# A change to a kernel

A Trainium2 kernel in Tile for eight cores. Each change is traced through the code before it is run; then its result is given, and at the end why.

## The inputs

From the reference program:

~~~python
D_MODEL = 2048
BATCH = 1
SEQ = 512
DEPTH = 2
CHUNK = 64
N_META = 16
D_A = D_MODEL // 2
CONV_WIDTH = 31
H_B = 8
DH_B = D_MODEL // (2 * H_B)
D_C = D_MODEL // 8
H_IDX = 16
D_IDX = 64
TOPK_MAX = 256
Q_BLOCK = 128
N_BUCKETS = 32
MAX_DISTANCE = 128
D_MIX_EVEN = D_A + H_B * DH_B
EVEN_SPLITS = (D_A, D_A, D_A, H_B * DH_B, D_C, H_B * DH_B, H_IDX * D_IDX, D_IDX, H_IDX)
P_EVEN = sum(EVEN_SPLITS)
H_C = 16
DK_C = D_MODEL // H_C
DV_C = D_MODEL // H_C
D_REC = H_C * DK_C
N_EVEN = (DEPTH + 1) // 2
N_ODD = DEPTH // 2
RMS_EPS = 1e-6
LN_EPS = 1e-5
NEG_INF = -1e30
kernel_name = 'chunk_causal_hybrid_conv_dsa_hgrn2'
_drawn_inputs = setup_float32
def setup_float32(seed: int = 0) -> dict:
    key = jax.random.key(0)
    ks = jax.random.split(key, 20)
    nrm = lambda k, shape, s: jax.random.normal(k, shape, jnp.float32) * s
    return {
        'x': nrm(ks[0], (BATCH, SEQ, D_MODEL), 1.0),
        'meta_tokens': nrm(ks[1], (N_META, D_MODEL), 1.0),
        'norm_gain': 1.0 + nrm(ks[2], (DEPTH, D_MODEL), 0.02),
        'final_norm_gain': 1.0 + nrm(ks[3], (D_MODEL,), 0.02),
        'rel_bias_table': nrm(ks[4], (N_BUCKETS, H_B), 0.5),
        'w_in_even': nrm(ks[5], (N_EVEN, D_MODEL, P_EVEN), D_MODEL ** -0.5),
        'conv_w': nrm(ks[6], (N_EVEN, CONV_WIDTH, D_A), CONV_WIDTH ** -0.5),
        'conv_b': nrm(ks[7], (N_EVEN, D_A), 0.01),
        'conv_ln_gain': 1.0 + nrm(ks[8], (N_EVEN, D_A), 0.02),
        'conv_ln_bias': nrm(ks[9], (N_EVEN, D_A), 0.01),
        'kv_norm_gain': 1.0 + nrm(ks[10], (N_EVEN, D_C), 0.02),
        'w_uk': nrm(ks[11], (N_EVEN, H_B, D_C, DH_B), D_C ** -0.5),
        'w_uv': nrm(ks[12], (N_EVEN, H_B, D_C, DH_B), D_C ** -0.5),
        'w_out_even': nrm(ks[13], (N_EVEN, D_MIX_EVEN, D_MODEL), D_MIX_EVEN ** -0.5),
        'w_in_odd': nrm(ks[14], (N_ODD, D_MODEL, 4 * D_REC), D_MODEL ** -0.5),
        'lb_logits': nrm(ks[15], (DEPTH, D_REC), 0.1),
        'rec_norm_gain': 1.0 + nrm(ks[16], (N_ODD, D_REC), 0.02),
        'w_out_odd': nrm(ks[17], (N_ODD, D_REC, D_MODEL), D_REC ** -0.5),
    }
def setup_float32(seed=0):
    import zlib
    import numpy as np
    out = dict(_drawn_inputs(seed))
    spreads = {}
    factors = {'norm_gain': 2.893,
     'final_norm_gain': 8.64,
     'conv_b': 8.0,
     'conv_ln_gain': 31.73,
     'conv_ln_bias': 58.231,
     'kv_norm_gain': 8.0,
     'lb_logits': 8.0,
     'rec_norm_gain': 25.773}
    for name, (base, spread) in spreads.items():
        noise = np.random.default_rng([zlib.crc32(name.encode()), seed]).standard_normal(out[name].shape)
        drawn = base * np.exp(spread * noise) if base else spread * noise
        out[name] = __import__('jax').numpy.asarray(drawn.astype(out[name].dtype))
    for name, factor in factors.items():
        out[name] = (out[name] * factor).astype(out[name].dtype)
    return out
def setup_inputs():
    return {k: jnp.asarray(v).astype(jnp.bfloat16) for k, v in setup_float32(0).items()}
~~~

## The kernel

This version passes the check below. Parts that the changes do not touch are left out, as marked.

~~~python
import math
import ml_dtypes
import numpy as np
import concourse.bass as bass
from concourse import mybir
BF = mybir.dt.bfloat16
F32 = mybir.dt.float32
ALU = mybir.AluOpType
ACT = mybir.ActivationFunctionType
AX = mybir.AxisListType
T = 528
D = 2048
# ... lines 13 to 43 left out
class _Consts:
# ... lines 45 to 48 left out
    def add(self, name, a):
# ... lines 50 to 56 left out
def _consts():
    b = _Consts()
    b.add("id", np.eye(128, dtype=np.float32))
    b.add("ones", np.ones((128, 128), np.float32))
    rel = np.arange(VLEN) - 527
    oh = (np.arange(32)[:, None] == _bucket(rel)[None, :]).astype(np.float32)
    b.add("onehot", oh)
# ... lines 64 to 66 left out
    b.add("causal", np.concatenate([caus[:, :264], caus[:, 264:]], 0))
# ... lines 68 to 72 left out
    b.add("sel0", np.concatenate([sel, 0 * sel], 0))
    b.add("sel1", np.concatenate([0 * sel, sel], 0))
    s = np.arange(128)[:, None]
    t = np.arange(128)[None, :]
    for L in (64, 32, 16):
        b.add(f"lv{L}", ((s // (2 * L) == t // (2 * L)) & (s % (2 * L) < L) & (t % (2 * L) >= L)).astype(np.float32))
    b.add("leaf", ((s // 16 == t // 16) & (s <= t)).astype(np.float32))
    f = _Consts()
    f.add("id", np.eye(128, dtype=np.float32))
    f.add("ones", np.ones((128, 128), np.float32))
# ... lines 83 to 86 left out
    f.add("selab", sa.reshape(66, 256))
# ... lines 88 to 92 left out
    f.add("fold", fold.reshape(128, 256))
    f.add("swap", np.roll(np.eye(128, dtype=np.float32), 64, axis=0))
    return b, f
def kernel(tc, ins, outs):
    nc = tc.nc
    G = [list(range(8))]
    pid = nc.partition_id()
    V, S, P, PE = nc.vector, nc.scalar, nc.gpsimd, nc.tensor
# ... lines 101 to 116 left out
    def gather(cc_pool_dst, src, pat):
        with tc.collective(replica_groups=G, shared_outs=[cc_pool_dst], sems=1) as cc:
            inc = cc.remote_dma_broadcast_einops(cc_pool_dst, src, remote_sem=cc.sems[0], repeat=pat)
            cc.wait_inc(cc.sems[0], inc, acquire=[cc_pool_dst])
    def a2a(dst, src):
        with tc.collective(replica_groups=G, shared_outs=[dst], sems=1) as cc:
            inc = cc.remote_dma_broadcast_einops(dst, src, remote_sem=cc.sems[0], rearrange="R p S f -> S p R f")
            cc.wait_inc(cc.sems[0], inc, acquire=[dst])
    per = tc.sbuf_pool(name="per", bufs=1)
    per_p = per.__enter__()
    ar_cm = tc.sbuf_pool(name="arena", bufs=1)
    ar = ar_cm.__enter__()
    def A(name, shape, dt, off):
        return ar.tile(shape, dt, name=name, offset=off)
    psw_cm = tc.psum_pool(name="psw", bufs=2)
    psw = psw_cm.__enter__()
    pso_cm = tc.psum_pool(name="pso", bufs=4)
    pso = pso_cm.__enter__()
    def wide():
        return psw.tile([128, 2, 512], F32, name="wide", tag="wide")
    def one():
        return pso.tile([128, 512], F32, name="one", tag="one")
    def oneb():
        return pso.tile([128, 1024], BF, name="oneb", tag="one")
    cbt = per_p.tile([128, cb.n], BF, name="cbt")
    cft = per_p.tile([128, cf.n], F32, name="cft")
    def B(name, rows=None, lo=0, hi=None):
        o, r, n = cb.at[name]
        return cbt[: (rows or r), o + lo : o + (n if hi is None else hi)]
    def F(name, rows=None, lo=0, hi=None):
        o, r, n = cf.at[name]
        return cft[: (rows or r), o + lo : o + (n if hi is None else hi)]
    mh = per_p.tile([128, 8], F32, name="mh")
    pv = per_p.tile([128, 64], F32, name="pv")
    wout1 = per_p.tile([128, 16, 256], BF, name="wout1")
    win2 = [None] * 4
    h = per_p.tile([128, 2, T], F32, name="h")
    rh1 = per_p.tile([128, T], F32, name="rh1")
    rs1 = per_p.tile([128, 8], F32, name="rs1")
    hg = [per_p.tile([128, 2, n], BF, name=f"hg{i}") for i, (_, n) in enumerate(HALF)]
    def rstd_cols(ss, n, scale, eps, pool, nm, eng=None):
        v = pool.tile([128, 8], F32, name=nm + "_v")
        r = pool.tile([128, 8], F32, name=nm + "_r")
        (eng or V).tensor_scalar(v[:, :n], ss, scale, eps, ALU.mult, ALU.add)
        P.tensor_tensor(r[:, :n], v[:, :n], mh[:, :n], ALU.pow)
        return r
    def diag_rows(o, r, rows, pool, nm):
        dg_ = pool.tile([128, 128], F32, name=f"{nm}_dg", bufs=2)
        V.tensor_scalar(dg_[:rows, :rows], F("id", rows, hi=rows), r, None, ALU.mult)
        PE.matmul(o, F("ones", rows), dg_[:rows, :rows], start=True, stop=True)
    def diag_all(o16, o512, r, off, nm):
        dd = A(f"{nm}_dd", [128, 5, 128], F32, off)
        V.tensor_tensor(
            dd[:], F("id").unsqueeze(1).to_broadcast([128, 5, 128]), r.unsqueeze(2).to_broadcast([128, 5, 128]), ALU.mult
        )
        PE.matmul(o512, F("ones"), dd[:, 1:5], start=True, stop=True)
        PE.matmul(o16, F("ones", 16), dd[:16, 0, :16], start=True, stop=True)
    man = tc.manual_schedule()
    man.__enter__()
    with tc.sbuf_pool(name="l0", bufs=1) as l0:
        warm = l0.tile([1, 8], F32, name="warm")
        sso = l0.tile([128, 8], F32, name="sso")
        ub = l0.tile([128, 30 + T], BF, name="ub")
        V.memset(warm[:], 0.0)
        V.memset(sso[:], 1.0)
        V.memset(ub[:, 0:30], 0.0)
        P.memset(mh[:], -0.5)
# ... lines 184 to 190 stand in the diff
        nc.scalar.dma_start(out=prow0[:], in_=g0[0].rearrange("(k p) -> k p", p=128))
# ... lines 192 to 198 stand in the diff
        prm("cb", ins["conv_b"][:, :], 1)
        prm("lng", ins["conv_ln_gain"][:, :], 1)
        prm("lnb", ins["conv_ln_bias"][:, :], 1)
        def pc(name, i=0):
            return pv[:, NP[name] + i : NP[name] + i + 1]
        xt = [A(f"xt{n}", [128, D], BF, 4096 * n) for n in range(4)]
        mt = A("mt", [16, D], BF, 20864)
        wqi = A("wqi", [128, 16, 128], BF, 41856)
# ... lines 207 to 217 left out
                dma(out=wqi[:], in_=w1v[:, :, bass.ds(pid * 128 + 5376, 128)])
        dma(out=mt[:], in_=meta[:, :])
        dma(out=wkw[:], in_=w1v[:, :, 6400:6480])
        dma(out=cft[:], in_=cf_dram[:])
        wm = A("wm", [128, 5, 16, 128], BF, 112256)
        def load_wm(si):
            base = (0, 1024, 3072, 4352, 2048)[si]
            dma(out=wm[:, si], in_=w1v[:, :, bass.ds(pid * 128 + base, 128)])
# ... lines 226 to 231 stand in the diff
        for half in range(2):
            pt = oneb()
            for k in range(8):
                PE.transpose(pt[:, 66 * k : 66 * k + 66], xo[:, 128 * (8 * half + k) : 128 * (8 * half + k) + 128], B("id", 66, hi=66))
            V.tensor_copy(xoT[:, 8 * half : 8 * half + 8].rearrange("p a b -> p (a b)"), pt[:, :528])
        rso = rstd_cols(sso[:, 0:1], 1, 1.0 / D, 1e-6, l0, "rso")
        xT = A("xT", [128, 16, T], BF, 62336)
        def xtrans(n):
            if n < 4:
                for half in range(2):
                    pt = oneb()
                    for k in range(8):
                        kk = 8 * half + k
                        PE.transpose(pt[:, 128 * k : 128 * k + 128], xt[n][:, 128 * kk : 128 * kk + 128], B("id"))
                    dst = xT[:, 8 * half : 8 * half + 8, 16 + 128 * n : 144 + 128 * n]
                    srcv = pt[:].rearrange("p (a b) -> p a b", b=128)
                    if half == 0:
                        S.copy(dst, srcv)
                    else:
                        V.tensor_copy(dst, srcv)
            else:
                pt = oneb()
                for k in range(16):
                    PE.transpose(pt[:, 16 * k : 16 * k + 16], mt[:, 128 * k : 128 * k + 128], B("id", 16, hi=16))
                V.tensor_copy(xT[:, :, 0:16], pt[:, :256].rearrange("p (a b) -> p a b", b=16))
        gb_ = pv[:, 0:16].unsqueeze(2)
        def hilo(src, n, nm, o1, o2):
            prod = A(nm + "_pr", [128, 16, n], F32, o1)
            hl = A(nm + "_hl", [128, 2, 16, n], BF, o2)
            gb = gb_.to_broadcast([128, 16, n])
            def hi(q):
                ks_ = slice(8 * q, 8 * q + 8)
                V.tensor_tensor(prod[:, ks_], src[:, ks_], gb[:, ks_], ALU.mult)
                S.copy(hl[:, 0, ks_], prod[:, ks_])
            def lo(q):
                ks_ = slice(8 * q, 8 * q + 8)
                V.tensor_tensor(hl[:, 1, ks_], prod[:, ks_], hl[:, 0, ks_], ALU.subtract)
# ... lines 269 to 285 stand in the diff
        load_wm(0)
        load_wm(1)
        prm("lb", ins["lb_logits"].rearrange("a (k p) -> (a k) p", p=128), 4, nc.sync)
# ... lines 289 to 295 stand in the diff
        xtrans(2)
        lo(0)
        lo(1)
        xtrans(3)
        xtrans(4)
        pq = one()
# ... lines 302 to 311 stand in the diff
            F("id", 66, hi=66).unsqueeze(1).to_broadcast([66, 8, 66]),
# ... lines 313 to 330 stand in the diff
        kw = l0.tile([66, 80], F32, name="kw")
        kw0 = l0.tile([66, 80], F32, name="kw0")
        kn = l0.tile([66, 64], F32, name="kn")
# ... lines 334 to 344 stand in the diff
        V.tensor_tensor(khl[:, 1], kn[:].unsqueeze(1).to_broadcast([66, 2, 64]), khl[:, 0], ALU.subtract)
# ... lines 346 to 364 stand in the diff
        wab = l0.tile([128, 8], F32, name="wab")
        V.tensor_scalar(wsg[:], pw[:, :8], 0.0, 2.0, ALU.is_ge, ALU.mult)
# ... lines 367 to 399 stand in the diff
        wc = A("wc", [128, 16, 256], BF, 104064)
        dma(out=wc[:], in_=w1v[:, :, 4096:4352])
        load_wm(2)
        wuk = l0.tile([128, 2, 128], BF, name="wuk")
        dma(out=wuk[:], in_=ins["w_uk"][0][0].rearrange("(a p) d -> p a d", p=128))
        load_wm(3)
        load_wm(4)
        wuv = l0.tile([128, 8, 2, 128], BF, name="wuv")
        for hh in range(8):
            dma(out=wuv[:, hh], in_=ins["w_uv"][0][hh].rearrange("(a p) d -> p a d", p=128))
        dma(out=wout1[:], in_=ins["w_out_even"][0].rearrange("(k p) n -> p k n", p=128))
        for si, off in ((1, 62336), (0, 70528), (2, 41856), (3, 50048)):
            win2[si] = A(f"win2{si}", [128, 16, 256], BF, off)
# ... lines 413 to 431 stand in the diff
        kv = kall[:].rearrange("p r (a j) -> p r a j", a=2)
        acc = [A(f"acc{i}", [128, T], F32, 8192 + 2112 * i) for i in range(2)]
        for p in range(8):
            sp = wide()
            for half in range(2):
                o = sp[:, half, :264]
                rs = slice(4 * half, 4 * half + 4)
                PE.matmul(o, qbd[:, p, 0], kv[:, rs, 0], start=True, stop=False)
                PE.matmul(o, qbd[:, p, 1], kv[:, rs, 0], start=False, stop=False)
                PE.matmul(o, qbd[:, p, 0], kv[:, rs, 1], start=False, stop=True)
            rl = A(f"rl{p}", [128, T], F32, 12416 + 2112 * (p % 2))
            S.activation(v2(rl[:]), sp[:, :, :264], ACT.Relu, scale=wab[:, p : p + 1])
            if p == 0:
# ... lines 445 to 458 stand in the diff
                sc[:, :264],
                F("fold", lo=128 * half, hi=128 * half + 128),
                acc[1][:, 264 * half : 264 * half + 264],
# ... lines 462 to 471 stand in the diff
            for it in range(lo, hi):
                a = work[it % 2] if it else score
                b_ = work[(it + 1) % 2]
                V.max(out=m8[:, 8 * it : 8 * it + 8], in_=a[:])
                if it < 15:
                    V.match_replace(out=b_[:], in_to_replace=m8[:, 8 * it : 8 * it + 8], in_values=a[:], imm_value=MARK)
        topk_rounds(0, 3)
        V.scalar_tensor_tensor(ub[:, 30:], th[:], 1.0, tv[:], ALU.add, ALU.mult)
# ... lines 480 to 486 left out
        P.memset(ssc[:], 1.0)
        S.activation(craw[:], pcl[:66, :256], ACT.Copy, scale=rso[:66, 0:1])
        S.activation(junk2[:, :256], craw[:], ACT.Square, accum_out=ssc[:66, 0:1])
        rsc = rstd_cols(ssc[:, 0:1], 1, 1.0 / 256, 1e-6, l0, "rsc", P)
        cn = l0.tile([66, 256], BF, name="cn")
        S.activation(cn[:], craw[:], ACT.Copy, scale=rsc[:66, 0:1])
        pb0, pb1 = one(), one()
        PE.matmul(pb0[:8, :512], tab[:], B("onehot", hi=512), start=True, stop=True)
        PE.matmul(pb1[:8, : VLEN - 512], tab[:], B("onehot", lo=512), start=True, stop=True)
        vt = l0.tile([8, VLEN], BF, name="vt")
        S.copy(vt[:, :512], pb0[:8, :512])
        S.copy(vt[:, 512:], pb1[:8, : VLEN - 512])
# ... lines 499 to 509 left out
        pcv = wide()
        def conv_half(half):
            for i in range(31):
                PE.matmul(pcv[:, half, :264], dg[:, i], ub[:, i + 264 * half : i + 264 * half + 264], start=(i == 0), stop=(i == 30))
        conv_half(0)
        pct = oneb()
        cmine = l0.tile([128, 132], BF, name="cmine")
        for a in range(2):
            PE.transpose(pct[:, 66 * a : 66 * a + 66], cn[:, 128 * a : 128 * a + 128], B("id", 66, hi=66))
        for a in range(2):
            S.activation(cmine[:, 66 * a : 66 * a + 66], pct[:, 66 * a : 66 * a + 66], ACT.Copy, scale=pc("kvg", a))
        call = l0.tile([128, 8, 132], BF, name="call")
        with tc.collective(replica_groups=G, shared_outs=[call[:]], sems=1) as cc:
            inc = cc.remote_dma_broadcast_einops(call[:], cmine[:], remote_sem=cc.sems[0], repeat="R p f -> S p R f")
            for b in range(4):
                P.tensor_copy(bias[b][:], bst[b][:, bass.ds(7 - pid, WB[b])])
            P.tensor_copy(biasm[:], bstm[:, bass.ds(7 - pid, 16)])
            cc.wait_inc(cc.sems[0], inc, acquire=[call[:]])
        cT = A("cT", [128, 2, T], BF, 8192)
        cv = call[:].rearrange("p r (a j) -> p a j r", a=2)
        for a in range(2):
            S.copy(cT[:, a].rearrange("p (j r) -> p j r", r=8), cv[:, a])
        conv_half(1)
        uc = l0.tile([128, T], BF, name="uc")
        uq = l0.tile([128, T], BF, name="uq")
        S.activation(v2(uc[:]), pcv[:, :, :264], ACT.Identity, bias=pc("cb"))
        S.activation(uq[:], uc[:], ACT.Square)
        pq_ = project(2, (0,))
        pst = one()
        stt = l0.tile([128, 10], F32, name="stt")
        P.memset(stt[:], 0.0)
        for n in range(5):
            rows, t0 = (16, 0) if n == 0 else (128, 16 + 128 * (n - 1))
            PE.matmul(pst[:rows, n : n + 1], uc[:, t0 : t0 + rows], B("ones", hi=1), start=True, stop=True)
            PE.matmul(pst[:rows, 5 + n : 6 + n], uq[:, t0 : t0 + rows], B("ones", hi=1), start=True, stop=True)
        S.copy(stt[:, 1:5], pst[:, 1:5])
        S.copy(stt[:, 6:10], pst[:, 6:10])
        S.copy(stt[:16, 0:1], pst[:16, 0:1])
        S.copy(stt[:16, 5:6], pst[:16, 5:6])
        sta = l0.tile([128, 8, 10], F32, name="sta")
        gather(sta[:], stt[:], "R p f -> S p R f")
        def norm_stats():
            sts = l0.tile([128, 10], F32, name="sts")
            V.tensor_reduce(sts[:], sta[:].rearrange("p r n -> p n r"), AX.X, ALU.add)
# ... lines 554 to 556 left out
            V.tensor_tensor(mu2[:], sts[:, 5:10], mu2[:], ALU.subtract)
            V.tensor_scalar(mu2[:], mu2[:], 0.0, None, ALU.max)
            return sts, rstd_cols(mu2[:], 5, 1.0, 1e-5, l0, "rln")
        lnx = l0.tile([128, T], F32, name="lnx", tag="tf32", bufs=2)
        lns = l0.tile([128, T], BF, name="lns")
        amine = l0.tile([128, T], BF, name="amine")
        aall = A("aall", [128, 8, T], BF, 79232)
        def norm_apply(sts, rln):
# ... lines 565 to 569 left out
            for t0, n_, pa_, pb_ in ((16, 512, pr2[:], pm2[:]), (0, 16, p16[:, :16], p16[:, 16:32])):
                tsl = slice(t0, t0 + n_)
                V.tensor_tensor(lnx[:, tsl], uc[:, tsl], pa_, ALU.mult)
                V.tensor_tensor(lnx[:, tsl], lnx[:, tsl], pb_, ALU.subtract)
            V.tensor_scalar(lnx[:], lnx[:], pc("lng"), pc("lnb"), ALU.mult, ALU.add)
            S.activation(lns[:], lnx[:], ACT.Tanh, scale=0.5)
            V.scalar_tensor_tensor(lns[:], lns[:], 1.0, lnx[:], ALU.add, ALU.mult)
        def amine_():
            V.scalar_tensor_tensor(amine[:], lns[:], 0.25, ga[:], ALU.mult, ALU.mult)
        nst = norm_stats()
        sw = one()
        PE.matmul(sw[:, :128], F("swap"), m8[:], start=True, stop=True)
        thr = l0.tile([128, 1], F32, name="thr")
        cand = l0.tile([128, 128], F32, name="cand")
        V.tensor_tensor(cand[:, 0:127], m8[:, 0:127], sw[:, 126::-1], ALU.min)
        V.tensor_tensor(cand[:, 127:128], m8[:, 127:128], sw[:, 127:128], ALU.max)
        V.tensor_reduce(thr[:], cand[:], AX.X, ALU.max)
        nm = l0.tile([128, 264], BF, name="nm")
# ... lines 588 to 594 stand in the diff
            PE.transpose(puk[:, 128 * a : 128 * a + 128], wuk[:, a], B("id"))
        wukT = l0.tile([128, 256], BF, name="wukT")
        S.activation(wukT[:], puk[:, :256], ACT.Copy, scale=128 ** -0.5)
        def to_send(dst, ps, fn):
            for half in range(2):
                S.activation(
                    dst[:, :, 33 * half : 33 * half + 33], ps[:, half, :264].rearrange("p (j r) -> p r j", r=8), fn
                )
        for a in range(2):
            pl = wide()
            for half in range(2):
                PE.matmul(
                    pl[:, half, :264], wukT[:, 128 * a : 128 * a + 128], qT[:, 264 * half : 264 * half + 264], start=True, stop=True
                )
            to_send(gsend[:, :, a], pl, ACT.Copy)
        qlat = A("qlat", [128, 8, 132], BF, 24032)
        a2a(qlat[:], gsend[:].rearrange("p a b c -> p a (b c)"))
        cs = A("cs", [128, 5, 256], BF, 10304)
        for n in range(5):
            rows = min(128, T - 128 * n)
            pt = oneb()
            for a in range(2):
                PE.transpose(pt[:rows, 128 * a : 128 * a + 128], cT[:, a, 128 * n : 128 * n + rows], B("id"))
            S.copy(cs[:rows, n], pt[:rows, :256])
        norm_apply(*nst)
        P.tensor_copy(win2[0][:, 0, 0:1], qlat[:, 0, 0:1])
# ... lines 621 to 627 stand in the diff
        load_win(3)
        wout2 = A("wout2", [128, 16, 256], BF, 30208)
        grv = qlat[:].rearrange("p h (a j) -> p h a j", a=2)
        qpk = A("qpk", [128, 2, 5, 128], BF, 38400)
        for a in range(2):
            V.tensor_copy(
                qpk[:, a, 0:4].rearrange("p b (h j) -> p b h j", h=8), grv[:, :, a, 2:66].rearrange("p h (b j) -> p b h j", b=4)
            )
            V.tensor_copy(qpk[:, a, 4, 0:16].rearrange("p (h j) -> p h j", h=8), grv[:, :, a, 0:2])
# ... lines 637 to 640 left out
        def att_qk(b, bank):
            rows, W, bs = geom(b)
            pieces = [(0, W)] if W <= 512 else [(0, 264), (264, 264)]
            for i, (s0, w) in enumerate(pieces):
# ... lines 645 to 647 left out
                PE.matmul(o, B("id", rows, hi=rows), bs[:rows, s0 : s0 + w], start=False, stop=(b < 0))
            pend[b] = (bank, pieces)
        def att_mask(b):
            rows, W, bs = geom(b)
            bank, pieces = pend[b]
            for i, (s0, w) in enumerate(pieces) if b >= 0 else ():
                for hf in range(2):
                    PE.matmul(
                        bank[:rows, i, :w].rearrange("p (j r) -> p j r", r=8)[:, :, 4 * hf : 4 * hf + 4],
                        B(f"sel{hf}", lo=128 * b, hi=128 * b + 128),
# ... lines 658 to 663 left out
            mx = l0.tile([128, 1], F32, name="mx", bufs=3)
            V.tensor_reduce(mx[:rows], lv, AX.XY, ALU.max, negate=True)
            pr = l0.tile([128, W], BF, name=f"pr{b}")
            sm = l0.tile([128, 1], F32, name="sm", bufs=5)
# ... lines 668 to 671 left out
        def att_scale(b):
            rows, W, pr, sm = pend[b]
            rr = l0.tile([128, 1], F32, name="rr", bufs=2)
            V.reciprocal(rr[:rows], sm[:rows])
            V.tensor_scalar(pr[:rows, :W], pr[:rows, :W], rr[:rows], None, ALU.mult)
        def att_t(b):
            rows, W, pr, sm = pend[b]
            ns = (W + 127) // 128
            pt = oneb()
            for n in range(ns):
                w = min(128, W - 128 * n)
                PE.transpose(pt[:w, 128 * n : 128 * n + rows], pr[:rows, 128 * n : 128 * n + w], B("id", rows, hi=rows))
            pT = l0.tile([128, 5, 128], BF, name="pT", bufs=5)
            if ns > 1:
                S.copy(pT[:, : ns - 1, :rows], pt[:, : 128 * (ns - 1)].rearrange("p (a b) -> p a b", b=128)[:, :, :rows])
# ... lines 687 to 717 left out
            V.tensor_tensor(
                bmine[i][:], pbo[:, : 8 * nj].rearrange("p (h j) -> p h j", h=8), gbr[:, :, j0 : j0 + nj], ALU.mult
            )
        def att_send(i):
            gather(ball[i][:], bmine[i][:].rearrange("p a b -> p (a b)"), "R p f -> S p R f")
        ga = l0.tile([128, T], BF, name="ga")
        tga = l0.tile([128, T], BF, name="tga")
        gate_o = [None]
# ... lines 726 to 734 stand in the diff
        att_qk(0, bw0[:, 0:1])
        att_qk(1, b1[:].unsqueeze(1))
        att_qk(2, b2[:].unsqueeze(1))
        att_qk(3, bw1[:])
        att_mask(-1)
        att_mask(0)
        att_mask(1)
        att_mask(2)
# ... lines 743 to 748 left out
        V.tensor_tensor(lbd[:], pv[:, NP["lb"] : NP["lb"] + 2], pv[:, NP["lb"] + 2 : NP["lb"] + 4], ALU.subtract)
        lbt = per_p.tile([128, 2], F32, name="lbt")
        S.activation(lbt[:], lbd[:], ACT.Tanh, scale=0.5)
# ... lines 752 to 754 left out
        V.tensor_scalar(fsc[:], lbt[:], 0.25, 0.25, ALU.mult, ALU.add)
        V.tensor_scalar(fbi[:], fsc[:], -1.0, 1.0, ALU.mult, ALU.add)
        V.tensor_scalar(fmn[:], fsc[:], 1.0, 2.4e-7, ALU.mult, ALU.add)
# ... lines 758 to 764 left out
        with tc.collective(replica_groups=G, shared_outs=[aall[:], ball[0][:]], sems=2) as cc:
            i0 = cc.remote_dma_broadcast_einops(aall[:], amine[:], remote_sem=cc.sems[0], repeat="R p f -> S p R f")
            i1 = cc.remote_dma_broadcast_einops(
                ball[0][:], bmine[0][:].rearrange("p a b -> p (a b)"), remote_sem=cc.sems[1], repeat="R p f -> S p R f"
            )
            cc.wait_inc(cc.sems[0], i0, acquire=[aall[:]])
            cc.wait_inc(cc.sems[1], i1, acquire=[ball[0][:]])
# ... lines 772 to 775 left out
        hsum = A("hsum", [128, 2, T], BF, 100800)
# ... lines 777 to 782 left out
        def y_mm(i, part):
            t0, n = HALF[i]
            if part == 0:
                pys[i] = wide()
# ... lines 787 to 795 left out
        def y_post(i):
            t0, n = HALF[i]
            for a in range(2):
                V.tensor_tensor(h[:, a, t0 : t0 + n], pys[i][:, a, :n], h[:, a, t0 : t0 + n], ALU.add)
                S.activation(hg[i][:, a], h[:, a, t0 : t0 + n], ACT.Copy, scale=pc("g1", a))
            for a in range(2):
                S.activation(hsum[:, a, t0 : t0 + n], h[:, a, t0 : t0 + n], ACT.Square)
        def y_stats(i):
            pss = one()
            for q, (c0, w) in enumerate(((0, 16), (16, 128), (144, 128)) if i == 0 else ((272, 128), (400, 128))):
                for a in range(2):
                    PE.matmul(pss[:w, q : q + 1], hsum[:, a, c0 : c0 + w], B("ones", hi=1), start=(a == 0), stop=(a == 1))
# ... lines 808 to 812 left out
        def y_send(i, between):
            with tc.collective(replica_groups=G, shared_outs=[hallp[i][:], hsa[i][:]], sems=2) as cc:
                i1 = cc.remote_dma_broadcast_einops(hallp[i][:], hg[i][:], remote_sem=cc.sems[1], repeat="R p a f -> S p R a f")
                between()
                i0 = cc.remote_dma_broadcast_einops(hsa[i][:], hst[i][:], remote_sem=cc.sems[0], repeat="R p f -> S p R f")
                cc.wait_inc(cc.sems[1], i1, acquire=[hallp[i][:]])
                cc.wait_inc(cc.sems[0], i0, acquire=[hsa[i][:]])
        def y_rstd(i):
# ... lines 821 to 823 left out
            V.tensor_reduce(hsr[:], hsa[i][:].rearrange("p r n -> p n r"), AX.X, ALU.add)
            hsv = per_p.tile([128, n], F32, name=f"hsv{i}")
            V.tensor_scalar(hsv[:], hsr[:], 1.0 / D, 1e-6, ALU.mult, ALU.add)
            P.tensor_tensor(rs1[:, c0 : c0 + n], hsv[:], mh[:, :n], ALU.pow)
# ... lines 828 to 837 left out
    with tc.sbuf_pool(name="l1", bufs=1) as l1:
# ... lines 839 to 859 left out
        def prev_(i):
            lo = 15 if i == 0 else 0
            return bcs[i][:, :, lo : lo + 256].rearrange("p h (c l) -> p h c l", l=128)[:, :, :, 0:1]
# ... lines 863 to 866 left out
        def seg(i, si, hd, o):
            n = LT[i]
            for k in range(16):
                PE.matmul(
                    o[:, hd], win2[si][:, k, 128 * hd : 128 * hd + 128], hallp[i][:, k // 2, k % 2], start=(k == 0), stop=(k == 15)
                )
        def seg_tile(i):
            return wide()[:, :, : LT[i]]
        def rows(i):
# ... lines 876 to 878 left out
            V.tensor_tensor(
                dd[:],
                F("id").unsqueeze(1).to_broadcast([128, m, 128]),
# ... lines 882 to 885 left out
            PE.matmul(pa[:, 0:256], F("ones"), dd[:, m - 2 : m], start=True, stop=True)
            t0 = HALF[i][0]
            if i == 0:
                PE.matmul(pa[:, 256:272], F("ones", 16), dd[:16, 0, :16], start=True, stop=True)
                S.activation(rh1[:, 0:16], pa[:, 256:272], ACT.Copy, scale=0.5)
                t0 = 16
            S.activation(rh1[:, t0 : t0 + 256], pa[:, 0:256], ACT.Copy, scale=0.5)
        def scale_tokens(i, o):
            t0, n = HALF[i]
            z = l1.tile([128, 2, n], F32, name=f"z{i}", tag="z", bufs=4)
            V.tensor_tensor(z[:], o, rh1[:, t0 : t0 + n].unsqueeze(1).to_broadcast([128, 2, n]), ALU.mult)
            return z
        def tanh_of(i, z):
            th_ = l1.tile([128, 2, LT[i]], BF, name=f"th{i}", tag="th", bufs=3)
            S.activation(th_[:], z[:], ACT.Tanh)
            return th_
        def silu_q(i, z, th_):
            V.scalar_tensor_tensor(qqs[i][:], th_[:], 1.0, z[:], ALU.add, ALU.mult)
        def silu_g(i, z, th_):
            V.scalar_tensor_tensor(ggs[i][:], th_[:], 1.0, z[:], ALU.add, ALU.mult)
        def forget(i, z):
            n = LT[i]
            S.activation(z[:], z[:], ACT.Tanh)
            for hd in range(2):
                V.tensor_scalar(z[:, hd], z[:, hd], fsc[:, hd : hd + 1], fbi[:, hd : hd + 1], ALU.mult, ALU.add)
            P.tensor_scalar(kks[i][:], z[:], -1.0, 1.0, ALU.mult, ALU.add)
# ... lines 912 to 914 left out
        def running(i, lf):
            if i == 1:
                V.tensor_copy(bcs[1][:, :, 0:1], bcs[0][:, :, 271:272])
            for hd in range(2):
                o = bcs[i][:, hd] if i == 0 else bcs[i][:, hd, 1:257]
                V.tensor_tensor_scan(
                    o, lf[:, hd], lf[:, hd], 0.0 if i == 0 else bcs[1][:, hd, 0:1], ALU.add, ALU.bypass
                )
        def seg_v(c):
# ... lines 924 to 930 left out
            S.activation(vvs[c][:rows_], pvv[:rows_, :256], ACT.Copy, scale=rs1[:rows_, c : c + 1])
        fac = [dict(), dict()]
        def dtile(i):
            return l1.tile([128, 2, N], F32, name=f"dl{i}", tag="dl", bufs=4)
        def etile(i, nm):
            return l1.tile([128, 2, N], BF, name=f"{nm}{i}", tag="e", bufs=7)
        def level_exp(i, L, eng):
# ... lines 938 to 941 left out
            eng.tensor_tensor(dv[:, :, :, :L], ref, bl[:, :, :, :L], ALU.subtract)
            eng.tensor_tensor(dv[:, :, :, L:], bl[:, :, :, L:], ref, ALU.subtract)
# ... lines 944 to 953 left out
        def leaf_exp(i):
            d = dtile(i)
            bl = b_(i).rearrange("p h (n l) -> p h n l", l=16)
            V.tensor_tensor(
# ... lines 958 to 960 left out
                ALU.subtract,
# ... lines 962 to 965 left out
            S.activation(e2[:], d[:], ACT.Exp, scale=-1.0)
# ... lines 967 to 973 left out
        def carry_exp(i, eng):
# ... lines 975 to 978 left out
            eng.tensor_tensor(
                d[:].rearrange("p h (c l) -> p h c l", l=128), bl, prev_(i).to_broadcast([128, 2, 2, 128]), ALU.subtract
# ... lines 981 to 984 left out
            eng.tensor_tensor(
# ... lines 986 to 988 left out
                ALU.subtract,
# ... lines 990 to 993 left out
            eng.tensor_tensor(dd_[:].unsqueeze(3)[:, :, :nk], last[:, :, :nk], prev_(i)[:, :, :nk], ALU.subtract)
# ... lines 995 to 997 left out
            if i == 0:
                dm = l1.tile([128, 2, 16], F32, name="dm")
                eng.tensor_tensor(dm[:], bcs[0][:, :, 15:16].to_broadcast([128, 2, 16]), bcs[0][:, :, 0:16], ALU.subtract)
# ... lines 1001 to 1016 left out
        def state_keys(i):
            nk = (2, 1)[i]
            kst = fac[i]["kst"]
            pkt_ = oneb()
            for hd in range(2):
                for c in range(nk):
                    PE.transpose(
                        pkt_[:, 256 * hd + 128 * c : 256 * hd + 128 * c + 128], kst[:, hd, 128 * c : 128 * c + 128], B("id")
                    )
            if i == 0:
                for hd in range(2):
                    PE.transpose(pkt_[:16, 512 + 128 * hd : 640 + 128 * hd], kmt[:, hd], B("id"))
                S.copy(kms[:], pkt_[:16, 512:768])
            ks = pt_("ks", i)
            S.copy(ks[:, :, : 128 * nk], pkt_[:, :512].rearrange("p (a b) -> p a b", a=2)[:, :, : 128 * nk])
# ... lines 1032 to 1034 left out
        def states(i):
# ... lines 1036 to 1049 left out
            for c in cs_:
                new = l1.tile([128, 256], F32, name="state", bufs=2)
                if c == 0:
                    V.tensor_copy(new[:], pus[c])
                else:
                    for hd in range(2):
                        hs_ = slice(128 * hd, 128 * hd + 128)
                        o = (c - 1) % 2
                        V.scalar_tensor_tensor(
                            new[:, hs_], cur_[0][:, hs_], dec[:, hd, o : o + 1], pus[c][:, hs_], ALU.mult, ALU.add
                        )
                s_b = l1.tile([128, 256], BF, name=f"s_b{c}")
                S.copy(s_b[:], new[:])
# ... lines 1063 to 1066 left out
        def scores(i):
            for nm_, key in LV:
# ... lines 1069 to 1076 left out
                V.tensor_tensor(
                    am[:].rearrange("p (c t) -> p c t", c=4),
                    pa[:].rearrange("p (c t) -> p c t", c=4),
                    B(nm_).unsqueeze(1).to_broadcast([128, 4, 128]),
# ... lines 1081 to 1084 left out
        def values(i):
            pos[i] = po, pss_ = one(), one()
            for hd in range(2):
# ... lines 1088 to 1094 left out
                o2 = l1.tile([128, 256], BF, name="o2", bufs=2)
                S.activation(o2[:], po[:, 256 * hd : 256 * hd + 256], ACT.Square)
                for ci in range(2):
                    PE.matmul(
                        pss_[:, 2 * hd + ci : 2 * hd + ci + 1],
                        o2[:, 128 * ci : 128 * ci + 128],
                        B("ones", hi=1),
# ... lines 1102 to 1104 left out
        def rms(i, between=lambda: None):
# ... lines 1106 to 1108 left out
            V.tensor_scalar(rv[:], pss_[:, :4], 1.0 / 128, 1e-6, ALU.mult, ALU.add)
            P.tensor_tensor(ro[:], rv[:], mh[:, :4], ALU.pow)
            V.tensor_tensor(
                rdd[i][:],
                F("id").unsqueeze(1).to_broadcast([128, 4, 128]),
# ... lines 1114 to 1116 left out
            on = l1.tile([128, 2, 256], F32, name="on")
            for hd in range(2):
                V.scalar_tensor_tensor(
                    on[:, hd],
                    ggs[i][:, hd, X0[i] : X0[i] + 256],
                    pc("rg", hd),
# ... lines 1123 to 1128 left out
            PE.matmul(pr_[:], F("ones"), rdd[i][:], start=True, stop=True)
# ... lines 1130 to 1134 left out
        def y2(i, parts=(0, 1)):
            ov = oall[i][:].rearrange("p r (a t) -> p r a t", a=2)
            t0 = 16 + 256 * i
            for a in parts:
# ... lines 1139 to 1143 left out
                V.tensor_tensor(h2s[i][:, a], py[:, :256], h[:, a, t0 : t0 + 256], ALU.add)
                S.activation(zfs[i][:, a], h2s[i][:, a], ACT.Copy, scale=pc("gf", a))
                S.activation(sq2[i][:, a], h2s[i][:, a], ACT.Square)
        def y2_rows(i):
            pt = oneb()
            for q in range(2):
                for a in range(2):
                    PE.transpose(
                        pt[:, 256 * q + 128 * a : 256 * q + 128 * a + 128], zfs[i][:, a, 128 * q : 128 * q + 128], B("id")
                    )
            S.copy(fins[i][:].rearrange("p a b -> p (a b)"), pt[:, :512])
            ps = one()
            for q in range(2):
                for a in range(2):
                    PE.matmul(
                        ps[:, q : q + 1], sq2[i][:, a, 128 * q : 128 * q + 128], B("ones", hi=1), start=(a == 0), stop=(a == 1)
                    )
            V.tensor_copy(st4[i][:], ps[:, :2])
        def o_send(cc, sem, i):
            return cc.remote_dma_broadcast_einops(
                oall[i][:], osend[i][:].rearrange("p a b -> p (a b)"), remote_sem=sem, repeat="R p f -> S p R f"
            )
        def fin_send(cc, sems, i):
            return (
                cc.remote_dma_broadcast_einops(st4a[i][:], st4[i][:], remote_sem=sems[0], repeat="R p f -> S p R f"),
                cc.remote_dma_broadcast_einops(
                    falls[i][:], fins[i][:].rearrange("p a b -> p (a b)"), remote_sem=sems[1], repeat="R p f -> S p R f"
                ),
            )
        def final(i):
            s4 = l1.tile([128, 2], F32, name=f"s4{i}")
            V.tensor_reduce(s4[:], st4a[i][:].rearrange("p r n -> p n r"), AX.X, ALU.add)
# ... lines 1176 to 1190 left out
        P.tensor_copy(wout2[:, 0, 0:1], hsa[1][:, 0, 0:1])
# ... lines 1192 to 1194 left out
        level_exp(0, 64, P)
# ... lines 1196 to 1203 left out
        level_exp(0, 32, P)
        level_exp(0, 16, P)
# ... lines 1206 to 1221 left out
        level_exp(1, 64, P)
        level_exp(1, 32, P)
# ... lines 1224 to 1232 left out
        level_exp(1, 16, P)
        gather(oall[0][:], osend[0][:].rearrange("p a b -> p (a b)"), "R p f -> S p R f")
# ... lines 1235 to 1258 left out
        with tc.collective(replica_groups=G, shared_outs=[st4a[0][:], falls[0][:], oall[1][:]], sems=3) as cc:
# ... lines 1260 to 1263 left out
            cc.wait_inc(cc.sems[2], i2, acquire=[oall[1][:]])
            cc.wait_inc(cc.sems[0], i0, acquire=[st4a[0][:]])
            cc.wait_inc(cc.sems[1], i1, acquire=[falls[0][:]])
# ... lines 1267 to 1269 left out
        with tc.collective(replica_groups=G, shared_outs=[st4a[1][:], falls[1][:]], sems=2) as cc:
            i0, i1 = fin_send(cc, cc.sems[0:2], 1)
            cc.wait_inc(cc.sems[0], i0, acquire=[st4a[1][:]])
            cc.wait_inc(cc.sems[1], i1, acquire=[falls[1][:]])
# ... lines 1274 to 1280 left out
~~~

## The check

Each version is built for the chip and then run in the instruction-level simulator with its race detector on. The run must end, and the outputs must be finite and agree with the reference within bounds. A version can fail by a data race, a semaphore race, a deadlock, NaN or inf, wrong values, a read of memory that it has not written, or a refusal by the build. The simulator fills memory that was never written with NaN and refuses most reads of bytes that still belong to an earlier tile. Tile gives a tile its slot at its first write; tiles of one tag take their slots in the order in which the code first writes them, while other ready work may be reordered; a deadlock over slots is found when the kernel is built.

## Change 1, to the kernel above

~~~diff
--- before.py
+++ after.py
@@ -184,7 +184,8 @@
         S.activation(warm[:], warm[:], ACT.Silu)
         dma(out=cbt[:, 0:256], in_=cb_dram[:, 0:256])
         prow0 = l0.tile([16, 128], BF, name="prow0")
-        prow = l0.tile([64, 128], BF, name="prow")
+        prow = l0.tile([36, 128], BF, name="prow")
+        prow2 = l0.tile([10, 128], BF, name="prow2")
         NP = {"g0": 0}
         cur = [0]
         g0 = ins["norm_gain"]
@@ -192,7 +193,10 @@
         xo = A("xo", [66, D], BF, 16640)
         def prm(name, ap, rows, eng=nc.gpsimd):
             NP[name] = 16 + cur[0]
-            eng.dma_start(out=prow[cur[0] : cur[0] + rows], in_=ap)
+            if cur[0] < 36:
+                eng.dma_start(out=prow[cur[0] : cur[0] + rows], in_=ap)
+            else:
+                eng.dma_start(out=prow2[cur[0] - 36 : cur[0] - 36 + rows], in_=ap)
             cur[0] += rows
         prm("cw", ins["conv_w"][0], 31)
         prm("kvg", ins["kv_norm_gain"][0].rearrange("(k p) -> k p", p=128), 2)
@@ -226,6 +230,11 @@
         pp0 = oneb()
         PE.transpose(pp0[:, :16], prow0[:], B("id", 16, hi=16))
         V.tensor_copy(pv[:, :16], pp0[:, :16])
+        pp = oneb()
+        PE.transpose(pp[:, :36], prow[:], B("id", 36, hi=36))
+        cwh = l0.tile([128, 31], F32, name="cwh")
+        V.tensor_copy(pv[:, 16:52], pp[:, :36])
+        V.tensor_scalar(cwh[:], pv[:, NP["cw"] : NP["cw"] + 31], 0.5, None, ALU.mult)
         xoT = l0.tile([128, 16, 66], BF, name="xoT")
         junk = A("junk", [128, D], BF, 24960)
         S.activation(junk[:66], xo[:], ACT.Square, accum_out=sso[:66, 0:1])
@@ -269,17 +278,17 @@
             return hl, hi, lo
         rrall = l0.tile([128, 8], F32, name="rrall")
         dg = A("cdiag", [128, 31, 128], BF, 96128)
-        cwh = l0.tile([128, 31], F32, name="cwh")
         def taps(lo, hi):
             for i in range(lo, hi):
                 P.tensor_scalar(dg[:, i], B("id"), cwh[:, i : i + 1], 1.0, ALU.mult, ALU.mult)
         xtrans(0)
         xtrans(1)
         qbd = A("qbd", [128, 8, 2, 128], BF, 4096)
-        P.memset(qbd[:], 0.0)
         xog = l0.tile([128, 16, 66], BF, name="xog")
         with tc.collective(replica_groups=G, shared_outs=[rrall[:]], sems=1) as cc:
             inc = cc.remote_dma_broadcast_einops(rrall[:], rso[:, 0:1], remote_sem=cc.sems[0], repeat="R p f -> S p (R f)")
+            taps(0, 14)
+            P.memset(qbd[:], 0.0)
             P.tensor_tensor(xog[:], xoT[:], gb_.to_broadcast([128, 16, 66]), ALU.mult)
             cc.wait_inc(cc.sems[0], inc, acquire=[rrall[:]])
         P.tensor_copy(wm[:, 0, 0, 0:1], rrall[:, 0:1])
@@ -289,7 +298,6 @@
         prm("rg", ins["rec_norm_gain"][0].rearrange("(k p) -> k p", p=128), 2, nc.sync)
         prm("gf", ins["final_norm_gain"].rearrange("(k p) -> k p", p=128), 2, nc.sync)
         prm("g1", g0[1].rearrange("(r k p) -> r k p", r=8, p=128)[bass.ds(pid, 1)].rearrange("a k p -> (a k) p"), 2, nc.sync)
-        npar = cur[0]
         wqi_hl, hi, lo = hilo(wqi, 128, "wqi", 45952, 54144)
         hi(0)
         hi(1)
@@ -302,10 +310,24 @@
         def qi_mm(hl, k0, k1):
             for k in range(k0, k1):
                 PE.matmul(pq[:], wqi_hl[:, hl, k], xT[:, k, 16:T], start=(hl == 0 and k == 0), stop=(hl == 1 and k == 15))
-        qi_mm(0, 0, 12)
+        xn = A("xn", [128, 16, T], BF, 79232)
+        def norm(k0, k1):
+            for k in range(k0, k1):
+                V.tensor_scalar(xn[:, k], xT[:, k], pc("g0", k), None, ALU.mult)
+        qi_mm(0, 0, 16)
         wkw_hl, hi, lo = hilo(wkw, 80, "wkw", 31616, 36736)
         hi(0)
         hi(1)
+        norm(0, 8)
+        lo(0)
+        lo(1)
+        qi_mm(1, 0, 16)
+        taps(14, 31)
+        norm(8, 16)
+        qsend = A("qsend", [128, 8, 2, 64], BF, 0)
+        pqv = pq[:].rearrange("p (j r) -> p r j", r=8)
+        S.copy(qsend[:, :, 0], pqv)
+        V.tensor_tensor(qsend[:, :, 1], pqv, qsend[:, :, 0], ALU.subtract)
         drr = A("drr", [66, 8, 66], F32, 25088)
         V.tensor_tensor(
             drr[:],
@@ -313,18 +335,6 @@
             rrall[:66].unsqueeze(2).to_broadcast([66, 8, 66]),
             ALU.mult,
         )
-        rh0 = l0.tile([128, T], F32, name="rh0")
-        pr0 = wide()
-        for half in range(2):
-            PE.matmul(pr0[:, half, :264], F("ones", 66), drr[:, 4 * half : 4 * half + 4], start=True, stop=True)
-        for half in range(2):
-            S.copy(
-                rh0[:].rearrange("p (j r) -> p r j", r=8)[:, 4 * half : 4 * half + 4],
-                pr0[:, half, :264].rearrange("p (r j) -> p r j", r=4),
-            )
-        lo(0)
-        lo(1)
-        qi_mm(0, 12, 16)
         pk = one()
         for k in range(16):
             PE.matmul(pk[:66, :160], xoT[:, k], wkw_hl[:, :, k], start=(k == 0), stop=(k == 15))
@@ -334,11 +344,6 @@
         khl = l0.tile([66, 2, 2, 64], BF, name="khl")
         kmine = l0.tile([128, 132], BF, name="kmine")
         S.copy(kw0[:], pk[:66, 0:80])
-        xn = A("xn", [128, 16, T], BF, 79232)
-        def norm(k):
-            V.scalar_tensor_tensor(xn[:, k], xT[:, k], pc("g0", k), rh0[:], ALU.mult, ALU.mult)
-        norm(0)
-        norm(1)
         V.tensor_tensor(kw[:], pk[:66, 80:160], kw0[:], ALU.add)
         V.tensor_scalar(kn[:], kw[:, :64], rso[:66, 0:1], None, ALU.mult)
         V.tensor_copy(khl[:, 0], kn[:].unsqueeze(1).to_broadcast([66, 2, 64]))
@@ -346,19 +351,45 @@
         wv = kw[:, 64:80].rearrange("p (a b) -> p a b", b=2)
         wev = l0.tile([66, 2, 8], F32, name="wev")
         V.tensor_copy(wev[:], wv.rearrange("p a b -> p b a"))
-        norm(2)
-        qi_mm(1, 0, 10)
+        qrecv = A("qrecv", [128, 8, 128], BF, 2048)
+        with tc.collective(replica_groups=G, shared_outs=[qrecv[:]], sems=1) as cc:
+            inc = cc.remote_dma_broadcast_einops(
+                qrecv[:], qsend[:].rearrange("p a b c -> p a (b c)"), remote_sem=cc.sems[0], rearrange="R p S f -> S p R f"
+            )
+            cc.wait_inc(cc.sems[0], inc, acquire=[qrecv[:]])
+        def project(si, halves=(0, 1), o=None):
+            o = o or wide()
+            for half in halves:
+                for k in range(16):
+                    PE.matmul(
+                        o[:, half, :264], wm[:, si, k], xn[:, k, 264 * half : 264 * half + 264], start=(k == 0), stop=(k == 15)
+                    )
+            return o
+        def v2(ap):
+            return ap.rearrange("p (a b) -> p a b", a=2)
+        def scaled(dst, o):
+            V.tensor_tensor(v2(dst), o[:, :, :264], v2(rh0[:]), ALU.mult)
+        rh0 = l0.tile([128, T], F32, name="rh0")
+        pr0 = wide()
+        for half in range(2):
+            PE.matmul(pr0[:, half, :264], F("ones", 66), drr[:, 4 * half : 4 * half + 4], start=True, stop=True)
+        for half in range(2):
+            S.copy(
+                rh0[:].rearrange("p (j r) -> p r j", r=8)[:, 4 * half : 4 * half + 4],
+                pr0[:, half, :264].rearrange("p (r j) -> p r j", r=4),
+            )
+        tv = l0.tile([128, T], F32, name="tv", tag="tf32", bufs=2)
+        pgv = project(0, (0,))
         pw = one()
         for a in range(2):
             PE.matmul(pw[:, :8], F("selab", lo=128 * a, hi=128 * a + 128), wev[:, a], start=(a == 0), stop=(a == 1))
         pkt = oneb()
         for a in range(2):
             PE.transpose(pkt[:, 66 * a : 66 * a + 66], khl[:, a].rearrange("p a b -> p (a b)"), B("id", 66, hi=66))
-        qi_mm(1, 10, 16)
-        pp = oneb()
-        PE.transpose(pp[:, :npar], prow[:npar], B("id", npar, hi=npar))
-        V.tensor_copy(pv[:, 16 : 16 + npar], pp[:, :npar])
-        V.tensor_scalar(cwh[:], pv[:, NP["cw"] : NP["cw"] + 31], 0.5, None, ALU.mult)
+        project(0, (1,), pgv)
+        pp2 = oneb()
+        PE.transpose(pp2[:, :10], prow2[:], B("id", 10, hi=10))
+        V.tensor_copy(pv[:, 52:62], pp2[:, :10])
         V.tensor_copy(kmine[:], pkt[:, :132])
         kall = l0.tile([128, 8, 132], BF, name="kall")
         wsg = l0.tile([128, 8], F32, name="wsg")
@@ -367,33 +398,11 @@
         V.tensor_scalar(wsg[:], wsg[:], -1.0, None, ALU.add)
         V.tensor_tensor(wab[:], pw[:, :8], wsg[:], ALU.mult)
         S.copy(h[:], xT[:, bass.ds(pid * 2, 2)])
-        def xrow(k):
-            t_ = A(f"xr{k}", [128, T], F32, 96128 if k == 12 else 104064 + 2112 * (k - 13))
-            P.tensor_tensor(t_[:], xT[:, k], rh0[:], ALU.mult)
-            S.activation(xn[:, k], t_[:], ACT.Copy, scale=pc("g0", k))
-        xrow(13)
-        xrow(14)
-        xrow(15)
         with tc.collective(replica_groups=G, shared_outs=[kall[:]], sems=1) as cc:
             inc = cc.remote_dma_broadcast_einops(kall[:], kmine[:], remote_sem=cc.sems[0], repeat="R p f -> S p R f")
-            xrow(12)
             cc.wait_inc(cc.sems[0], inc, acquire=[kall[:]])
-        for k in range(3, 7):
-            norm(k)
-        qsend = A("qsend", [128, 8, 2, 64], BF, 0)
-        pqv = pq[:].rearrange("p (j r) -> p r j", r=8)
-        S.copy(qsend[:, :, 0], pqv)
-        V.tensor_tensor(qsend[:, :, 1], pqv, qsend[:, :, 0], ALU.subtract)
-        qrecv = A("qrecv", [128, 8, 128], BF, 2048)
-        with tc.collective(replica_groups=G, shared_outs=[qrecv[:]], sems=1) as cc:
-            inc = cc.remote_dma_broadcast_einops(
-                qrecv[:], qsend[:].rearrange("p a b c -> p a (b c)"), remote_sem=cc.sems[0], rearrange="R p S f -> S p R f"
-            )
-            cc.wait_inc(cc.sems[0], inc, acquire=[qrecv[:]])
-        for k in range(7, 12):
-            norm(k)
-        P.tensor_copy(cbt[:, 256:257], qrecv[:, 0, 0:1])
-        taps(0, 31)
+        P.tensor_copy(cbt[:, 256:257], kall[:, 0, 0:1])
+        scaled(tv[:], pgv)
         dma(out=cbt[:, 256:], in_=cb_dram[:, 256:])
         tab = l0.tile([32, 8], BF, name="tab")
         dma(out=tab[:], in_=ins["rel_bias_table"][:, :])
@@ -413,19 +422,7 @@
         def load_win(si):
             dma(out=win2[si][:], in_=wiv[:, :, bass.ds(pid * 256 + 2048 * si, 256)])
         load_win(1)
-        def project(si, halves=(0, 1), o=None):
-            o = o or wide()
-            for half in halves:
-                for k in range(16):
-                    PE.matmul(
-                        o[:, half, :264], wm[:, si, k], xn[:, k, 264 * half : 264 * half + 264], start=(k == 0), stop=(k == 15)
-                    )
-            return o
-        def v2(ap):
-            return ap.rearrange("p (a b) -> p a b", a=2)
-        tv = l0.tile([128, T], F32, name="tv", tag="tf32", bufs=2)
-        pgv = project(0)
-        S.copy(v2(tv[:]), pgv[:, :, :264])
+        th = l0.tile([128, T], F32, name="th", tag="tf32", bufs=2)
         qrv = qrecv[:].rearrange("p a (b c) -> p a b c", c=64)
         V.tensor_copy(qbd[0:64, :, :, 0:64], qrv[0:64])
         V.tensor_copy(qbd[64:128, :, :, 64:128], qrv[64:128])
@@ -445,14 +442,7 @@
                 V.tensor_scalar(acc[0][:], rl[:], wsg[:, 0:1], None, ALU.mult)
             else:
                 V.scalar_tensor_tensor(acc[p % 2][:], rl[:], wsg[:, p : p + 1], acc[(p + 1) % 2][:], ALU.mult, ALU.add)
-        th = l0.tile([128, T], F32, name="th", tag="tf32", bufs=2)
-        pgg = wide()
-        def gate_mm(half):
-            for k in range(16):
-                PE.matmul(
-                    pgg[:, half, :264], wm[:, 1, k], xn[:, k, 264 * half : 264 * half + 264], start=(k == 0), stop=(k == 15)
-                )
-        gate_mm(0)
+        pgg = project(1)
         sc = one()
         for half in range(2):
             PE.matmul(
@@ -462,10 +452,10 @@
                 start=(half == 0),
                 stop=(half == 1),
             )
-        gate_mm(1)
-        S.activation(v2(th[:]), pgg[:, :, :264], ACT.Tanh, scale=0.5)
         score = A("score", [128, 264], F32, 16640)
         work = [A(f"work{i}", [128, 264], F32, 17696 + 1056 * i) for i in range(2)]
+        scaled(th[:], pgg)
+        S.activation(th[:], th[:], ACT.Tanh, scale=0.5)
         V.scalar_tensor_tensor(score[:], B("causal"), NEG, sc[:, :264], ALU.mult, ALU.add)
         m8 = l0.tile([128, 128], F32, name="m8")
         def topk_rounds(lo, hi):
@@ -588,7 +578,7 @@
         V.scalar_tensor_tensor(nm[:], score[:], thr[:], B("causal"), ALU.is_lt, ALU.max)
         qT = l0.tile([128, T], BF, name="qT")
         project(2, (1,), pq_)
-        S.copy(v2(qT[:]), pq_[:, :, :264])
+        scaled(qT[:], pq_)
         gsend = A("gsend", [128, 8, 2, 66], BF, 20864)
         puk = oneb()
         for a in range(2):
@@ -621,7 +611,9 @@
         load_win(0)
         load_win(2)
         gbs = A("gbs", [128, 8, 66], BF, 22976)
-        to_send(gbs[:], project(3), ACT.Silu)
+        gbz = l0.tile([128, T], F32, name="gbz", tag="tf32", bufs=2)
+        scaled(gbz[:], project(3))
+        to_send(gbs[:], v2(gbz[:]), ACT.Silu)
         gbr = A("gbr", [128, 8, 66], BF, 26144)
         a2a(gbr[:], gbs[:])
         P.tensor_copy(win2[3][:, 0, 0:1], gbr[:, 0, 0:1])
@@ -726,9 +718,10 @@
         def gate_a():
             gate_o[0] = project(4)
         def gate_post():
-            o = gate_o[0][:, :, :264]
-            S.activation(v2(tga[:]), o, ACT.Tanh, scale=0.5)
-            V.scalar_tensor_tensor(v2(ga[:]), v2(tga[:]), 1.0, o, ALU.add, ALU.mult)
+            gaz = l0.tile([128, T], F32, name="gaz", tag="tf32", bufs=2)
+            scaled(gaz[:], gate_o[0])
+            S.activation(tga[:], gaz[:], ACT.Tanh, scale=0.5)
+            V.scalar_tensor_tensor(ga[:], tga[:], 1.0, gaz[:], ALU.add, ALU.mult)
         bw0, bw1 = wide(), wide()
         b1, b2 = one(), one()
         att_qk(-1, bw0[:, 1:2])
~~~

### Trace

1. The hunks, in order.
   - `prow` becomes `[36, 128]`, `prow2` `[10, 128]` is new, and `prm` branches at 36.
   - `pp` (tag "one"), the `pv[:, 16:52]` copy and `cwh` move to just after `pp0`.
   - `taps(0, 14)` and `memset(qbd)` go inside the `rrall` collective.
   - `npar` goes.
   - `qi_mm(0, 0, 16)`, `norm` without `rh0`, `lo`, `qi_mm(1, 0, 16)`, `taps(14, 31)` and `qsend` now come early.
   - The `rh0` block moves down and the `xrow` tiles go.
   - The `qrecv` collective goes before `kall`; `project`, `v2` and `scaled` are defined early.
   - `pgv` is projected in two parts, and `pp2` fills `pv[:, 52:62]`.
   - The `cbt` guard reads `kall`.
   - `scaled` is applied to `tv`, `th`, `qT`, `gbz` and `gaz`; the last two join tag "tf32".

2. Parameter rows. Before the split: `cw` 31, `kvg` 2, `cb` 1, `lng` 1, `lnb` 1, which is 36. The starts are 0, 31, 33, 34, 35, all below 36, and the last write is `prow[35:36]`. Then `lb` 4 at `cur` 36 goes to `prow2[0:4]`, `rg` to `[4:6]`, `gf` to `[6:8]`, `g1` to `[8:10]`. All 10 rows are filled. `NP["lb"]` is 16 + 36 = 52, and `pv[:, 52:62]` receives 10 columns, so the `g1` index 60..61 fits. Every name that a printed `pc` uses has a printed `prm`.

3. Is any row read before it is written? `PE.transpose(pp[:, :36], prow[:], ...)` stands after all five printed early `prm` calls, and `pp2` after the four late ones. Tile makes the waits for those DMAs. The identity comes from `cbt[:, 0:256]`, where "id" is the first constant added, and that DMA precedes. A bf16 transpose writes slots in pairs by the Trainium skill's PSUM page; 36 and 10 are even and start at column 0, so no stray half-word. Closed.

4. `cwh` and the taps. `V.tensor_scalar(cwh[:], pv[:, NP["cw"] : ...+31], 0.5, ...)` reads `pv` columns 16..46, written one line above. `taps` on P then reads `cwh[:, i]` for 0..13 and later 14..30: 31 in all, matching `dg[:, 0..30]`. `dg` is at 96128 with 31·128·2 = 7936 bytes, ending at 104064. `xn` is at 79232 plus 16896, ending at 96128; `wc` begins at 104064. The old `xr12` at 96128 is removed, so nothing printed shares `dg`'s bytes this early. All operands are SBUF, legal for GpSimd.

5. `qbd` memset. Its bytes are 4096..8192, the bytes of `xt1`. The readers are the transposes of `xtrans(1)`, which precede it in the code, so the memset waits on them. The later fills `qbd[0:64, ...]` and `qbd[64:128, ...]` still follow it. Inside the collective it sits between the send of `rso` and the wait on `rrall`; P depends there on V and PE work written earlier, not on `rrall`. No cycle.

6. Query projection. `qi_mm(0, 0, 16)` issues k = 0 with `start` and k = 1..15; `qi_mm(1, 0, 16)` ends at k = 15 with `stop`. One group, one bank, nothing else in the bank. `hi` and `lo` are rebound by `hilo(wkw, ...)`: does `lo(0)` now hit the wrong closure? The `wqi` versions ran `lo(0)`, `lo(1)` before `xtrans(3)`, so the later pair rightly fills `wkw_hl`, before `pk` reads it. `xtrans(4)` has completed `xT` columns 0..15 in code order before `norm`.

7. `xn` rows: `norm(0, 8)` gives 0..7 and `norm(8, 16)` gives 8..15. All sixteen are there before `project(0, (0,))`. `xn` now lacks the row factor. Each printed `project` consumer should therefore multiply by `rh0`: si 0 in `scaled(tv[:], pgv)`, 1 in `scaled(th[:], pgg)`, 2 in `scaled(qT[:], pq_)`, 3 in `scaled(gbz[:], ...)`, 4 in `scaled(gaz[:], ...)`. All five are covered. The gates apply the factor before the nonlinearity: `th` goes through `Tanh` afterwards with scale 0.5, `gbz` through Silu, `gaz` through `Tanh`. The factor is per token and constant along the contraction, so the algebra agrees. `craw` has its own `rso` scale in an untouched line; the lines that form `pcl` are left out.

8. `qsend` at 0..2048 and `qrecv` at 2048..4096 lie over `xt0`, read last by `xtrans(0)`. The send is now earlier, but still behind all of `pq`, which follows `xtrans(4)`. `qrecv` is named in `shared_outs`, and the collective's own wait acquires it. The `qrecv` then `kall` order is the same on all cores, each with its own wait. Nothing printed inverts it.

9. `rh0`. `drr` at 25088..27200 is written after `rrall`, over the `junk` bytes, whose use ended earlier. `wkw_pr` is at 31616, `qrecv` ends at 4096, so `drr` survives until `pr0` reads it. `rh0` is filled for r = 0..3 and 4..7, all 528 tokens in the same j·8 + r order. Its first reader, `scaled(tv[:], pgv)`, is later. `scaled` closes over `rh0`, bound before any call.

10. Wide PSUM, two slots. `pr0` takes one, `pgv` the other; `pr0` is freed by the two S copies. `project(0, (1,), pgv)` writes the second bank of the same tile with its own `start` at k = 0. `pgv` is freed at `scaled(tv[:], pgv)`, before the `sp` loop. The eight `sp` tiles alternate, each freed by its Relu. `pgg` then takes a slot and is freed by `scaled(th[:], pgg)`, before `pcv` and `pq_` fill both. `pcv` is freed by `uc`, `pq_` by `scaled(qT[:], pq_)`, before `pl`. `project(3)` comes after both `pl` and is freed by `gbz`. No request stands before the release it needs.

11. Tag "one", four slots. `pp` is one more short tile, read at once. After `pq` come `pk`, `pw`, `pkt`, `pp2`; `pp2` needs the slot of `pq`, whose last reader is the `qsend` subtraction, earlier. Closed.

12. Tag "tf32", two slots. First writes in order: `tv`, `th`, `lnx`, `gbz`, `gaz`. `lnx` needs `tv` gone: its last read is the `ub[:, 30:]` line, before `norm_apply(*nst)`. `gbz` needs `th` gone: same line. `gaz` needs `lnx` gone: its last read is `V.scalar_tensor_tensor(lns[:], lns[:], 1.0, lnx[:], ...)` inside `norm_apply`, which runs before `gate_post` is even defined. The call of `gate_post` is left out, but cannot precede that. No slot cycle.

13. Operand legality. `scaled` has one PSUM and one SBUF tensor, within the one-PSUM-input rule of the Trainium skill's PSUM page. Shapes are `[128, 2, 264]` on all three. `to_send(gbs[:], v2(gbz[:]), ...)` indexes `ps[:, half, :264]`, which is the full width 264. `tga`, `ga` and `gaz` are all `[128, 528]`. The guard copy `cbt[:, 256:257]` from `kall[:, 0, 0:1]` is SBUF to SBUF in bf16, and the DMA over those bytes follows.

14. Space. `prow` keeps 256 bytes per partition, `prow2` adds 256, and `gbz` and `gaz` reuse slots. The total cannot be formed from the printed lines, and growth is small.

15. Weighing. No step left a fault. The riskiest new access is `gaz` and `gbz` in the shared "tf32" slots; it is closed by the `ub[:, 30:]` line and by the last read of `lnx` in `norm_apply`. Missing row scaling would be next, and step 7 finds all five projections scaled. What remains is left-out lines that might read `xn` or `prow`. The forecast is a pass.

Verdict before the run: it passes the check (chance of passing: 86 in 100).

### Result

The version passed the check.

## Why change 1 passed

A near version read memory that it had not written, or went out of bounds:

~~~text
concourse.bass_interp.WorkerFailure: Worker process crashed during simulation: 1 (exit code 1), 2 (exit code 1), 3 (exit code 1), 4 (exit code 1), 5 (exit code 1), 6 (exit code 1), 7 (exit code 1), 8 (exit code 1)
Worker 1 raised RuntimeError: Attempt to read data for sbuf tensor qbd_135 (id: 19) accessed memory that's potentially conflicting with
- xt1_149 (line 130, id: 25)
(The other workers' errors are in this exception's `raised`, and on stderr.)
~~~

From that version to this one:

~~~diff
--- before.py
+++ after.py
@@ -182,5 +182,4 @@
         V.memset(ub[:, 0:30], 0.0)
         P.memset(mh[:], -0.5)
-        qbd = A("qbd", [128, 8, 2, 128], BF, 4096)
         S.activation(warm[:], warm[:], ACT.Silu)
         dma(out=cbt[:, 0:256], in_=cb_dram[:, 0:256])
@@ -285,8 +284,10 @@
         xtrans(0)
         xtrans(1)
+        qbd = A("qbd", [128, 8, 2, 128], BF, 4096)
         xog = l0.tile([128, 16, 66], BF, name="xog")
         with tc.collective(replica_groups=G, shared_outs=[rrall[:]], sems=1) as cc:
             inc = cc.remote_dma_broadcast_einops(rrall[:], rso[:, 0:1], remote_sem=cc.sems[0], repeat="R p f -> S p (R f)")
             taps(0, 14)
+            P.memset(qbd[:], 0.0)
             P.tensor_tensor(xog[:], xoT[:], gb_.to_broadcast([128, 16, 66]), ALU.mult)
             cc.wait_inc(cc.sems[0], inc, acquire=[rrall[:]])
~~~

The change could most easily have broken at `qbd`. The only printed data writes are `V.tensor_copy(qbd[0:64, :, :, 0:64], qrv[0:64])` and `V.tensor_copy(qbd[64:128, :, :, 64:128], qrv[64:128])`, which cover two diagonal blocks of 64 partitions by 64 columns in each of the 16 slices of 128 by 128, half of the tile. The products such as `PE.matmul(o, qbd[:, p, 0], kv[:, rs, 0], ...)` read all 128 partitions and all 128 columns. `P.memset(qbd[:], 0.0)`, moved by the change into the `rrall` collective, supplies the other half. It stands after `xtrans(1)`, the printed reader of `xt1`, whose 4096 bytes from offset 4096 are exactly those of `qbd`.

The near version declares `qbd` early, and the diff to this version adds that memset without removing one. The place of the declaration does not decide, because Tile gives a tile its slot at its first write. With only the diagonal blocks written, the other blocks still belonged to `xt1`. Its message names that pair, a read of `qbd` conflicting with `xt1`. It does not name the instruction; the matmul is the likely reader. The deciding rule is the check's: most reads of bytes that still belong to an earlier tile are refused, and this one was. The memset before change 1, right after `xtrans(1)`, gave the same protection.

The other rewrites also hold. All five `project` results are multiplied by `rh0`, and both parts of the parameter rows, 36 and 10, are transposed before use.

On a chip. No chip run of this version is shown, and a pass in the simulator leaves that open.

The trace in hindsight. The forecast was right. Step 5 comes nearest: it orders the memset after the readers of `xt1` and before the fills. It does not say that the memset alone writes the off-diagonal blocks, which is what the near version lacked, and step 15 ranks the "tf32" slots riskiest instead. Step 2 has false words: "Every name that a printed `pc` uses has a printed `prm`". `g0` has none; it comes from `NP = {"g0": 0}`, with columns 0..15 filled from `pp0`. Steps 7, 12 and 14 left unseen lines open (`pcl`, the call of `gate_post`, the space total); the pass settles them for the check.

To carry over. When a zero fill is moved in a kernel with tiles at shared offsets, compare the region the later partial writes cover with the region the reader takes, and confirm that the fill still runs after the earlier tile's last read.
